# A change to a kernel

A Trainium2 kernel in raw Bass. Each change is traced through the code before it is run; then its result is given, and at the end why.

## The inputs

From the reference program:

~~~python
D_MODEL = 1024
BATCH = 1
SEQ = 256
DEPTH = 1
CHUNK = 64
Q_BLOCK = 128
HEAD_DIM = 64
D_MIX = D_MODEL
SB_HEADS = 8
SB_WIDTH = SB_HEADS * HEAD_DIM
RW_WIDTH = D_MIX - SB_WIDTH
RW_HEADS = RW_WIDTH // HEAD_DIM
DECAY_LORA = 64
AAA_LORA = 64
GATE_LORA = 128
RW_PROJ = 3 * RW_WIDTH + DECAY_LORA + AAA_LORA + GATE_LORA
PROJ_WIDTH = 3 * SB_WIDTH + RW_PROJ
D_FF = 2816
FFN_HALF = 0.5
RMS_EPS = 1e-6
LNX_EPS = 64e-5
GRID_W = 64
CTX_LEN = 256
EPS = 1e-6
N_HEADS = 8
HEAD_DIM_2 = D_MODEL // 16
QK_W = N_HEADS * 2 * HEAD_DIM_2
V_W = N_HEADS * 2 * HEAD_DIM_2
ATTN_SCALE = HEAD_DIM_2 ** -0.5
ROT_FREQS = HEAD_DIM_2 // 4
ROPE_BASE = 10000.0
LAMBDA_STD = 0.1
F_GROUPS = 4
F_GROUP_DIM = D_MODEL // 8
F_W = F_GROUPS * F_GROUP_DIM
Q_OFF = 0
K_OFF = Q_OFF + QK_W
V_OFF = K_OFF + QK_W
F_OFF = V_OFF + V_W
GA_OFF = F_OFF + F_W
GF_OFF = GA_OFF + D_MODEL
PROJ_W = GF_OFF + D_MODEL
N_GROUPS = 4
EXPERTS_PER_GROUP = 4
N_EXPERTS = N_GROUPS * EXPERTS_PER_GROUP
def setup_inputs(seed=0):
    out = dict(first_inputs(seed))
    for name, value in second_inputs(seed + 1).items():
        if name != "x":
            out[name + "_2"] = value
    return out
def setup_inputs(seed=0):
    import zlib
    import numpy as np
    out = dict(_drawn_inputs(seed))
    spreads = {}
    factors = {'sb_q_norm': 3.624,
     'sb_k_norm': 3.914,
     'rw_w2': 5.597,
     'rw_a0': 3.681,
     'rw_k_k': 4.615,
     'rw_k_a': 3.308,
     'rw_ln_w': 3.91,
     'rw_ln_b': 8.0,
     'norm_ffn2': 3.319,
     'b_mod_2': 3.524,
     'norm1_g_2': 8.0,
     'norm2_g_2': 6.545,
     'lam_q1_2': 64.0,
     'lam_k1_2': 64.0,
     'lam_q2_2': 5.192,
     'lam_k2_2': 4.702,
     'subln_g_2': 8.0,
     'b_router_group_2': 8.0,
     'b_router_expert_2': 8.0,
     'final_g_2': 8.106}
    for name, (base, spread) in spreads.items():
        noise = np.random.default_rng([zlib.crc32(name.encode()), seed]).standard_normal(out[name].shape)
        drawn = base * np.exp(spread * noise) if base else spread * noise
        out[name] = __import__('jax').numpy.asarray(drawn.astype(out[name].dtype))
    for name, factor in factors.items():
        out[name] = (out[name] * factor).astype(out[name].dtype)
    return out
~~~

## The kernel

This version passes the check below. Parts that the changes do not touch are left out, as marked.

~~~python
from contextlib import ExitStack
import numpy as np
import concourse.bass as bass
from concourse import mybir
P = 128
F32 = mybir.dt.float32
F32R = mybir.dt.float32r
U32 = mybir.dt.uint32
ACT = mybir.ActivationFunctionType
ALU = mybir.AluOpType
AX_X = mybir.AxisListType.X
T = 256
TT = T // P
D = 1024
KT = D // P
D_FF = 2816
FFC = D_FF // 256
# ... lines 18 to 109 left out
def build(nc, a, out):
    ctx = ExitStack()
    with ctx:
        shared = {
            "act_mix": [("tanh_w", 1), ("sig_g", 1), ("sig_w", 4), ("sig_a", 4), ("decays", 3), ("w_end", 1),
# ... lines 115 to 121 stand in the diff
                       ("gram_b", 4), ("gram_k", 4)],
            "pe_rms": [("sbo_ms", 2), ("y_mean", 2), ("y_var", 2)],
            "pe_tail": [("dft_1", 4), ("dft_2", 2), ("heads_ss", 4), ("logits", 1), ("places", 1), ("moe_sum", 1),
                        ("final_gain", 1)],
                        "dve_mix": [("cum", 2), ("kk_raw", 4), ("bonus_prod", 1), ("kk_unit", 1), ("b_bar", 1), ("k_bar", 1),
# ... lines 127 to 133 stand in the diff
                                  ("root", 2, ("n1", "n2", "n3", "ctx", "n4", "n5", "n6")),
                                  ("scaled", 2, ("n1", "n2", "n3", "ctx", "n4", "n5")),
                                  ("turned", 4, ("n1", "n2", "n3", "ctx", "n4", "n5")),
                                  ("cols_a", 4, ("n2", "ctx", "n4", "n5")),
                                  ("cols_v", 4, ("n2", "ctx", "n4", "n5")),
                                  ("hi", 8, ("n1", "n3")), ("lo", 8, ("n1", "n3")),
# ... lines 140 to 146 left out
        for group, events in shared.items():
            count = 0
            for name, n in events:
                base[name] = (group, count)
                count += n
        def S(name):
            group = base.get(name, (name, 0))[0]
            if group not in sems:
                sems[group] = ctx.enter_context(nc.semaphore(group))
            return sems[group]
        def W(name, n):
            before = base.get(name, (name, 0))[1]
            return S(name), n + before if before else n
        def sb(name, shape):
            return ctx.enter_context(nc.sbuf_tensor(name, shape, F32))
# ... lines 162 to 169 left out
        hall, hall_r = with_r("hall", [P, 2, KT, T])
        gb = sb("gb", [P, 2, D])
# ... lines 172 to 174 left out
        ps = ctx.enter_context(nc.psum_tensor("ps", [P, 8, 512], F32))
# ... lines 176 to 181 left out
        def A(blk, n=1024, off=0):
            return arena[:, blk * 1024 + off:blk * 1024 + off + n]
        def AR(blk, n=1024, off=0):
            return arena_r[:, blk * 1024 + off:blk * 1024 + off + n]
# ... lines 186 to 188 left out
        def slot(n):
            return ring[:, (n % RING) * SLOT:(n % RING + 1) * SLOT]
        def cols(n):
            return slot(n).rearrange("p (k n) -> p k n", k=KT)
# ... lines 193 to 199 stand in the diff
        def n_split(n):
            return n if n < N_WIN else n - (N_FFN2 - N_WIN)
        def hi_cols(n):
            return hi(n).rearrange("p (k n) -> p k n", k=KT)
        def lo_cols(n):
            return lo(n).rearrange("p (k n) -> p k n", k=KT)
        def hi_rows(n):
            return hi(n).rearrange("p (k n) -> p k n", k=2)
        def lo_rows(n):
            return lo(n).rearrange("p (k n) -> p k n", k=2)
# ... lines 210 to 212 left out
        norm_after = {"n2": ("x1_done", 4), "n3": ("x2_done", 4), "n4": ("x3_done", 4), "n5": ("x4_done", 4)}
        N_FFN1 = 0
        N_WIN = N_FFN1 + 3 * FFC
        N_WOUT = N_WIN + 13
        N_FFN2 = N_WOUT + 4
        N_WIN2 = N_FFN2 + 3 * FFC
        N_GATES = N_WIN2 + 14
        N_FO = N_WIN2 + 22
        N_AO = N_FO + 2
        N_O2 = N_AO + 4
        N_EXP = N_O2 + 4
# ... lines 224 to 235 left out
        wmod, wmod_2 = ([A(j, 2048).rearrange("p (k n) -> p k n", k=KT) for j in js] for js in ((0, 2), (4, 6)))
        mod_acc, mod_acc_2, ctx_acc = A(4, 4096), A(8, 2048), A(10, 2048)
        mod_prod = [A(2, 2048).rearrange("p (k n) -> p k n", k=KT)] * 2
        sg = A(19).rearrange("p (b n) -> p b n", b=2)
        hid, hid_lo, hid_hi = (m.rearrange("p (b f n) -> p b f n", b=2, f=2) for m in (A(20), AR(20), AR(12)))
# ... lines 241 to 261 left out
        mix = [tiles(26), tiles(2)]
# ... lines 263 to 274 left out
        both_hi, both_lo = AR(23, 4096).rearrange("p (c k n) -> p c k n", c=2, k=KT), hall_r
# ... lines 276 to 278 left out
        f_t, four_t = tiles(14), tiles(14)
        ga, gf = (A(j, 2048).rearrange("p (k n) -> p k n", k=8) for j in (15, 17))
        rope_raw, rope_sh = ([A(j + g, 512).rearrange("p (f n) -> p f n", f=2) for g in range(2)] for j in (19, 21))
        probs = [A(19 + j).rearrange("p (i n) -> p i n", i=2) for j in range(4)]
        att = [A(23 + j).rearrange("p (t n) -> p t n", t=TT) for j in range(2)]
        att_t = [tiles(j) for j in range(2)]
        heads = A(25, 2048).rearrange("p (h n) -> p h n", h=8)
# ... lines 286 to 295 stand in the diff
        pick, pick_g = (A(3, 256, j).rearrange("p (t n) -> p t n", t=TT) for j in (0, 256))
        pick_t = A(3, 256, 512).rearrange("p (t n) -> p t n", t=TT)
        pos_tab, gate_tab = A(4, 132), A(4, 132, 132)
        n_rounds = A(4, 1, 264)
# ... lines 300 to 302 left out
        def banks(b0):
            return ps[:, b0:b0 + 2, :].rearrange("p b (f n) -> p (b f) n", f=2)
# ... lines 305 to 313 left out
        def _(sp):
            def load(n, src, it=None, per=0):
                if n >= RING:
                    sp.wait_ge(*W("w_used", at(n - RING + 1, it, per)))
                view = slot(n).rearrange("p (k n) -> p k n", k=src.shape[1])
# ... lines 319 to 323 left out
            def ffn(n0, tag):
                def chunk(i, it=None):
                    load(n0 + n_gate(i), c256(tag + "_gate", at(i, it, 2)), it, 6)
                    load(n0 + n_up(i), c256(tag + "_up", at(i, it, 2)), it, 6)
                    if i >= 1:
                        load(n0 + n_down(i - 1), r256(tag + "_down", at(i - 1, it, 2)), it, 6)
# ... lines 330 to 336 left out
                load(n0 + n_down(FFC - 1), r256(tag + "_down", FFC - 1))
# ... lines 338 to 342 left out
            for c in range(4):
                load(N_WOUT + c, r256("w_out", c))
            ffn(N_FFN2, "ffn2")
            W2_ORDER = (4, 5, 6, 7, 0, 1, 2, 3) + tuple(range(8, 22))
            for j, c in enumerate(W2_ORDER):
                load(N_WIN2 + j, c256("w_in_2", c))
            for c in range(2):
                load(N_FO + c, w_four[:, :, c * 512:(c + 1) * 512])
            for c in range(4):
                load(N_AO + c, c256("w_attn_out_2", c))
            for c in range(4):
                load(N_O2 + c, r256("w_out_2", c))
# ... lines 355 to 373 left out
        def _(pool):
# ... lines 375 to 404 left out
            pool.wait_ge(*W("w_used", N_FFN1 + 3 * FFC))
# ... lines 406 to 425 left out
            pool.wait_ge(*W("w_used", N_FFN2))
            modulate("2", wmod_2, 4, 0, [(mod_prod, ctx_acc), (wmod_2, mod_acc_2)])
            pool.wait_ge(*W("x4_done", 4))
# ... lines 429 to 432 left out
        def _(pe):
            def weight(n, it=None, per=0):
                pe.wait_ge(*W(f"w_in_slot{n % RING}", at(16 * (n // RING + 1), it, 16 * per // RING)))
            def split_weight(n, it=None, per=0):
                pe.wait_ge(*W("w_lo", at(n_split(n) + 1, it, per)))
            def mm(out_, lhsT, rhs, start=True, stop=True, group=False):
                return pe.matmul(out_, lhsT, rhs, start=start, stop=stop, skip_group_check=group)
            def norm_transposes(tag, b0=0, src=None):
                for t in range(TT):
                    pe.wait_ge(*W(tag + "_scaled", t + 1))
                    for k in range(KT):
                        m = pe.transpose(ps[:, b0 + k // 2, (k % 2) * T + t * P:(k % 2) * T + (t + 1) * P],
                                         (xn if src is None else src)[:, t, k * P:(k + 1) * P], ident)
                        if t == TT - 1 and k % 2:
                            m.then_inc(S(tag + "_turned"), 1)
# ... lines 448 to 450 left out
            def mm3(out_, w, h, start=True, stop=True, group=False):
                for i, j in ((0, 0), (1, 0), (0, 1)):
                    m = pe.matmul(out_, w[i], h[j], start=start and i + j == 0, stop=stop and j == 1,
                                  skip_group_check=group)
                return m
            def ffn(n0, tag):
                def half(n, bank, it, first=False):
                    split_weight(n, it, 6)
                    for f in range(2):
                        for k in range(KT):
                            if first and f == 0:
                                pe.wait_ge(*W(tag_of_norm[tag] + "_lo", k + 1))
                            m = mm3(ps[:, bank, f * T:(f + 1) * T],
                                    [w[:, k, f * P:(f + 1) * P] for w in (hi_cols(n), lo_cols(n))],
                                    [h_hi[:, k, :], h_lo[:, k, :]], start=k == 0, stop=k == KT - 1)
                    m.then_inc(S("w_used"), 1)
                def down(i, it=None):
                    n = n0 + n_down(i)
                    split_weight(n, it, 6)
                    pe.wait_ge(*W(tag + "_hidden", at(i + 1, it, 2)))
                    for f in range(2):
                        for t in range(TT):
                            for h in range(2):
                                m = mm3(ps[:, 4 + 2 * t + h, :],
                                        [z[:, i % 2, f, t * P:(t + 1) * P] for z in (hid_hi, hid_lo)],
                                        [w[:, f, h * 512:(h + 1) * 512] for w in (hi_rows(n), lo_rows(n))],
                                        start=i == 0 and f == 0, stop=i == FFC - 1 and f == 1, group=True)
                    m.then_inc(S("w_used"), 1)
                def chunk(i, it=None):
                    if i >= 2:
                        pe.wait_ge(*W(tag + "_silu", at(i - 1, it, 2)))
                    half(n0 + n_gate(i), 2 * (i % 2), it, i == 0)
                    if i >= 2:
                        pe.wait_ge(*W(tag + "_hidden", at(i - 1, it, 2)))
                    half(n0 + n_up(i), 2 * (i % 2) + 1, it)
# ... lines 486 to 494 left out
                if n0 == N_FFN2:
                    pe.wait_ge(*W("mod_kept_2", 16))
                    pe.wait_ge(*W("f2_hidden", FFC))
# ... lines 498 to 504 stand in the diff
                        for t in range(TT):
                            for h in range(2):
                                m = mm(ps[:, 4 + 2 * t + h, :], lhs(2 * c + f)[:, t * P:(t + 1) * P],
                                       rows(n0 + c)[:, f, h * 512:(h + 1) * 512],
                                       start=c == 0 and f == 0, stop=c == 3 and f == 1, group=True)
                    m.then_inc(S("w_used"), 1)
# ... lines 511 to 515 left out
            norm_transposes("n1", 4)
# ... lines 517 to 533 left out
            norm_transposes("n2")
            normed("n2")
            h_t = hall[:, 1]
            def project(j, token_major=False):
                n = N_WIN + j
                weight(n)
                if j >= 4:
                    pe.wait_ge(*W("win_copied", j - 3))
                for f in range(2):
                    for k in range(KT):
                        if token_major:
                            m = mm(ps[:, j % 4, f * 256:(f + 1) * 256], h_t[:, k, f * P:(f + 1) * P],
                                   cols(n)[:, k, :], start=k == 0, stop=k == KT - 1)
                        else:
                            m = mm(ps[:, j % 4, f * T:(f + 1) * T], cols(n)[:, k, f * P:(f + 1) * P], h_t[:, k, :],
                                   start=k == 0, stop=k == KT - 1)
                m.then_inc(S("w_used"), 1)
            lora_w, lora_a, lora_g = small_w["w2"], small_w["a2"], small_w["g2"]
            def four(b0, f, sem):
                for k in range(4):
                    m = f(ps[:, b0 + k // 2, (k % 2) * T:(k % 2 + 1) * T], k)
                    if k % 2:
                        m.then_inc(S(sem), 1)
# ... lines 557 to 579 left out
            def by_token(src, b0, sem):
                for t in range(TT):
                    for k in range(4):
                        m = pe.transpose(ps[:, b0 + t, k * P:(k + 1) * P], src[:, k, t * P:(t + 1) * P], ident)
                    m.then_inc(S(sem), 1)
# ... lines 585 to 603 left out
            def gram(src, t, b0, sem):
                for h in range(8):
# ... lines 606 to 609 left out
                    if h % 4 == 3:
                        m.then_inc(S(sem), 1)
# ... lines 612 to 661 left out
            def inv(level, t, what):
                for h in range(8):
# ... lines 664 to 666 left out
                    for q in range(2):
                        half = slice(q * CH, (q + 1) * CH)
# ... lines 669 to 690 left out
            for c in range(NCH):
                t, base = c // 2, (c % 2) * CH
                rows_ = slice(base, base + CH)
# ... lines 694 to 726 left out
            pe.wait_ge(*W("y_kept", 4))
            four(4, lambda o, k: mm(o, head_mean, y_rw[:, k, :]), "y_mean")
            pe.wait_ge(*W("y_sq", 2))
# ... lines 730 to 736 stand in the diff
            pe.wait_ge(*W("mod_cols", 3))
            pe.wait_ge(*W("f2_hidden", FFC))
            norm_transposes("ctx", 0, ctx_x)
            def product(j, group, part=slice(0, 2)):
                n = N_WIN2 + j
                split_weight(n)
                if j >= 2:
                    pe.wait_ge(*W("w2_copied", j - 1))
                b0 = 2 * (j % 2)
                if group == "v":
                    for t in range(4):
                        for k in range(KT):
                            m = mm3(ps[:, b0 + t // 2, (t % 2) * 256:(t % 2 + 1) * 256],
                                    [z[:, t // 2, k, (t % 2) * P:(t % 2 + 1) * P] for z in (both_hi, both_lo)],
                                    [hi_cols(n)[:, k, :], lo_cols(n)[:, k, :]], start=k == 0, stop=k == KT - 1)
                else:
                    for f in range(2):
                        for k in range(KT):
                            if group == "k":
                                o = ps[:, b0 + f, part.start * T:part.stop * T]
                                h = [z[:, part, k, :] for z in (both_hi, both_lo)]
                            else:
                                o = ps[:, b0, f * T:(f + 1) * T]
                                h = [z[:, 1, k, :] for z in (both_hi, both_lo)]
                            m = mm3(o, [w[:, k, f * P:(f + 1) * P] for w in (hi_cols(n), lo_cols(n))], h,
                                    start=k == 0, stop=k == KT - 1)
                if part.stop == 2:
                    m.then_inc(S("w_used"), 1)
            pe.wait_ge(*W("ctx_lo", 1))
            for j in range(2):
                product(j, "k", slice(0, 1))
            norm_transposes("n4", 4)
            pe.wait_ge(*W("n4_lo", 1))
            for j in range(2):
                product(j, "k", slice(1, 2))
# ... lines 772 to 784 left out
            pe.wait_ge(*W("lam_prod", 1))
            mm(ps[:, 1, 0:2], ones, small[:, 34:36]).then_inc(S("lam_sum"), 1)
            def weights_by_key(h):
                for t in range(TT):
# ... lines 789 to 793 left out
                    m.then_inc(S("att_turned"), 1)
# ... lines 795 to 818 left out
            pe.wait_ge(*W("dft_mid", 4))
            dft_n = C("dft_n").rearrange("p (t c n) -> p t c n", t=TT, c=2)
            for g in range(4):
                for t in range(TT):
                    for c in range(2):
                        m = mm(ps[:, 2 + g // 2, (g % 2) * T:(g % 2 + 1) * T], dft_mid[:, t, g, c * P:(c + 1) * P],
                               dft_n[:, t, c, :], start=t == 0 and c == 0, stop=t == 1 and c == 1)
                if g % 2:
                    m.then_inc(S("dft_2"), 1)
            pe.wait_ge(*W("heads_sq", 2))
            for h in range(8):
# ... lines 830 to 856 stand in the diff
                for k in range(KT):
                    mm(ps[:, 0, 32 * t:32 * t + 20], hall[:, 1, k, t * P:(t + 1) * P], w_route[:, k, :],
                       start=k == 0, stop=False)
                m = mm(ps[:, 0, 32 * t:32 * t + 20], ones[0:1, :], row_f[:, 1024:1044], start=False)
# ... lines 861 to 870 left out
            pe.wait_ge(*W("x4_done", 4))
            for b in range(4):
                m = mm(ps[:, 4 + b, :], zero_blk, cst[:, 0:512], stop=False, group=True)
            m.then_inc(S("gathered"), 1)
            def scatter(i):
# ... lines 876 to 878 left out
                for t in range(TT):
                    for h in range(2):
                        m = mm(ps[:, 4 + 2 * t + h, :], pick_t[:, t, :], y_e[:, h * 512:(h + 1) * 512], start=False,
                               stop=False, group=True)
# ... lines 883 to 885 left out
            with pe.Fori(0, n_r * (E // 2)) as i:
                pe.wait_ge(*W("picked", i + 1))
                for k in range(KT):
# ... lines 889 to 896 left out
                for e in range(2):
                    for w in range(2):
                        for c in range(2):
                            n = N_EXP + 4 * e + 2 * w + c
                            weight(n, i, 12)
                            for k in range(KT):
                                m = mm(ps[e * SLOTS:(e + 1) * SLOTS, w, c * 256:(c + 1) * 256],
                                       h_sel[:, k, e * SLOTS:(e + 1) * SLOTS], cols(n)[:, k, :], start=k == 0,
                                       stop=k == KT - 1)
                            m.then_inc(S("w_used"), 1)
# ... lines 907 to 916 left out
                for e in range(2):
                    for c in range(2):
                        n = N_EXP + 8 + 2 * e + c
                        weight(n, i, 12)
                        for f in range(2):
                            for h in range(2):
                                m = mm(ps[e * SLOTS:(e + 1) * SLOTS, 2 + h, :],
                                       hs_t[:, 2 * c + f, e * SLOTS:(e + 1) * SLOTS],
                                       rows(n)[:, f, h * 512:(h + 1) * 512], start=c == 0 and f == 0,
                                       stop=c == 1 and f == 1, group=True)
                        m.then_inc(S("w_used"), 1)
            scatter(n_r * (E // 2)).then_inc(S("moe_sum"), 1)
            for h in range(2):
                m = mm(ps[:, h, :], ones[0:1, :], row_f[:, h * 512:(h + 1) * 512])
            m.then_inc(S("final_gain"), 1)
        @block.scalar
        def _(act):
            def f(out_, in_, func, **kw):
                return act.activation(out_, in_, func, **kw)
# ... lines 936 to 945 left out
            def norm_cols(tag, gain, shift=None, b0=0, c=1):
                for k in range(4, 8):
                    act.wait_ge(*W(tag + "_turned", k // 2 + 1))
                    f(hall[:, c, k, :], ps[:, b0 + k // 2, (k % 2) * T:(k % 2 + 1) * T], ACT.Identity,
                      scale=gain(k), bias=shift(k) if shift else 0.0).then_inc(S(tag + "_cols_a"), 1)
# ... lines 951 to 955 left out
            def split(n, it=None, per=0):
                act.wait_ge(*W(f"w_in_slot{n % RING}", at(16 * (n // RING + 1), it, 16 * per // RING)))
                if n >= HI_RING:
                    act.wait_ge(*W("w_used", at(n - HI_RING + 1, it, per)))
                f(hi(n), slot(n), ACT.Copy).then_inc(S("w_hi"), 1)
# ... lines 961 to 976 left out
            def ffn(n0, tag):
                def chunk(i, it=None):
                    act.wait_ge(*W("w_used", at(n0 + n_gate(i) + 1, it, 6)))
# ... lines 980 to 992 left out
            for g in range(2):
                for h in range(2):
                    bank = 1 + h if g == 0 else (3 if h == 0 else 0)
                    act.wait_ge(*W("gates_summed", 2 * g + h + 1))
                    f(gb[:, g, h * 512:(h + 1) * 512], ps[:, bank, :], ACT.Copy).then_inc(S("gates_kept"), 1)
# ... lines 998 to 1002 left out
            def copy_out(j):
                act.wait_ge(*W("w_used", N_WIN + j + 1))
# ... lines 1005 to 1015 left out
                f(o, bank, ACT.Copy).then_inc(S("win_copied"), 1)
# ... lines 1017 to 1036 left out
            f(w_end, w_in_.rearrange("p k (c n) -> p k c n", n=CH)[:, :, :, CH - 1], ACT.Copy).then_inc(
# ... lines 1038 to 1041 left out
            for h in range(2):
                act.wait_ge(*W("lora_g", h + 1))
                f(g_rw[:, 2 * h:2 * h + 2, :], ps[:, 4 + h, :].rearrange("p (f n) -> p f n", f=2),
                  ACT.Copy).then_inc(S("g_copied"), 1)
# ... lines 1046 to 1057 left out
            for t in range(TT):
                act.wait_ge(*W("b_turned", t + 1))
                f(b_tok[:, t, :], ps[:, 4 + t, :], ACT.Copy).then_inc(S("b_tok"), 1)
# ... lines 1061 to 1067 left out
            for t in range(TT):
                act.wait_ge(*W("k_turned", t + 1))
                f(k_tok[:, t, :], ps[:, 6 + t, :], ACT.Copy).then_inc(S("k_tok"), 1)
# ... lines 1071 to 1102 left out
            for level in range(6):
                for t in range(TT):
# ... lines 1105 to 1109 left out
                    f(inv_x[:, 8 * t:8 * t + 8, :], ps[:, t, :].rearrange("p (i n) -> p i n", n=CH),
                      ACT.Copy).then_inc(S("x_kept"), 1)
            for c in range(NCH):
# ... lines 1113 to 1115 left out
                f(rhs_z[rows_, c % 2, :], ps[rows_, 0, :], ACT.Copy).then_inc(S("rhs_kept"), 1)
                act.wait_ge(*W("rec_y", c + 1))
                f(y_rw[:, :, c * CH:(c + 1) * CH], ps[:, 2 + c % 2, 0:256].rearrange("p (k n) -> p k n", k=4),
                  ACT.Copy).then_inc(S("y_kept"), 1)
# ... lines 1120 to 1126 left out
            for n in range(HI_RING):
                split(N_FFN2 + n)
# ... lines 1129 to 1137 left out
            def mod(j, k):
                return modc[:, 8 * j + k:8 * j + k + 1]
            def high(c, tag):
                act.wait_ge(*W(tag + "_cols_v", 4))
                act.wait_ge(*W(tag + "_cols_a", 4))
                f(both_hi[:, c], hall[:, c], ACT.Copy).then_inc(S(tag + "_high"), 1)
            split(N_WIN2)
            act.wait_ge(*W("mod_cols", 3))
            norm_cols("ctx", lambda k: mod(5, k), lambda k: mod(4, k), 0, 0)
            high(0, "ctx")
            split(N_WIN2 + 1)
            norm("n4")
            split(N_WIN2 + 2)
            norm_cols("n4", lambda k: mod(1, k), lambda k: mod(0, k), 4)
            high(1, "n4")
            halves = lambda b: ps[:, b, :].rearrange("p (f n) -> p f n", f=2)
            for j in range(22):
                act.wait_ge(*W("w_used", N_WIN2 + j + 1))
                b0 = 2 * (j % 2)
                if j < 4:
                    f(k_all[:, 2 * j:2 * j + 2, 0:T], ps[:, b0:b0 + 2, 0:T], ACT.Copy)
                if j < 8:
                    if j >= 2:
                        act.wait_ge(*W("roped", j - 1))
                    f(rope_raw[j % 2], ps[:, b0:b0 + 2, T:2 * T] if j < 4 else halves(b0),
                      ACT.Copy).then_inc(S("w2_copied"), 1)
                elif j < 12:
                    f(v_all[:, :, (j - 8) * 256:(j - 7) * 256], banks(b0), ACT.Copy).then_inc(S("w2_copied"), 1)
                else:
                    o = f_t if j < 14 else ga if j < 18 else gf
                    first = 2 * ((j - 12) % 2 if j < 14 else (j - 14) % 4)
                    f(o[:, first:first + 2, :], halves(b0), ACT.Copy).then_inc(S("w2_copied"), 1)
                if j + HI_RING < 22:
                    if j + HI_RING == 14:
                        act.wait_ge(*W("roped", 8))
                    split(N_WIN2 + j + HI_RING)
# ... lines 1174 to 1183 left out
            def keep_head(h):
                act.wait_ge(*W("att_o", h + 1))
                f(heads[:, h, :], ps[:, 1, 0:T], ACT.Copy).then_inc(S("heads_kept"), 1)
# ... lines 1187 to 1189 left out
            for h in range(8):
                if h + 1 < 8:
                    attend(h + 1)
                for t in range(TT):
                    act.wait_ge(*W("att_turned", 2 * h + t + 1))
                    if h >= 2 and t == 0:
                        act.wait_ge(*W("att_o", h - 1))
                    f(att_t[h % 2][:, :, t * P:(t + 1) * P], ps[:, 2 + t, :].rearrange("p (k n) -> p k n", k=4),
                      ACT.Copy).then_inc(S("att_t"), 1)
                if h:
                    keep_head(h - 1)
            keep_head(7)
            act.dma_start(w_route[:, :, 0:4], a["w_router_group_2"].rearrange("(k p) n -> p k n", p=P)).then_inc(
                S("route_in"), 16)
# ... lines 1204 to 1209 stand in the diff
                    f(dft_mid[:, t, 2 * g:2 * g + 2, :], halves(4 + 2 * t + g), ACT.Copy).then_inc(S("dft_mid"), 1)
            act.wait_ge(*W("heads_kept", 8))
            for j in range(2):
                f(heads_sq[:, 4 * j:4 * j + 4, :], heads[:, 4 * j:4 * j + 4, :], ACT.Square).then_inc(
                    S("heads_sq"), 1)
            for g in range(2):
                act.wait_ge(*W("dft_2", g + 1))
# ... lines 1217 to 1231 stand in the diff
            f(rt(9, 2), rt(8, 2), ACT.Exp).then_inc(S("route_exp"), 1)
            act.wait_ge(*W("y_kept_v", 1))
            act.sem_inc(S("y_kept_a"), 1)
            act.wait_ge(*W("rounds", 1))
            n_r = act.value_load(n_rounds[0:1, 0:1].bitcast(U32), min_val=1, max_val=4)
            with act.Fori(0, n_r * (E // 2)) as i:
                act.wait_ge(*W("gathered", i * 2 + 3))
                for k in range(4, 8):
                    f(h_sel[:, k, :], ps[:, 1, (k - 4) * P:(k - 3) * P], ACT.Identity, scale=mod(3, k),
                      bias=mod(2, k)).then_inc(S("h_sel_a"), 1)
                for e in range(2):
                    half = slice(e * SLOTS, (e + 1) * SLOTS)
                    act.wait_ge(*W("w_used", i * 12 + (N_EXP + 4 * e + 2)))
                    f(hs[half, :], ps[half, 0, :], ACT.Silu).then_inc(S("hs_silu"), 1)
                act.wait_ge(*W("hs_turned", i + 1))
                f(hs_t, ps[:, 2, :].rearrange("p (k n) -> p k n", k=4), ACT.Copy).then_inc(S("hs_t"), 1)
                act.wait_ge(*W("w_used", i * 12 + (N_EXP + 12)))
                f(y_e[:, 0:512], ps[:, 2, :], ACT.Copy).then_inc(S("y_kept_a"), 1)
            act.wait_ge(*W("x5_done", 4))
            for t in range(TT):
                f(gated[:, t, :], x[:, t, :], ACT.Square, accum_out=ssum[:, t:t + 1]).then_inc(S("n6_ss"), 1)
# ... lines 1253 to 1256 left out
        def _(v):
            steps = [0]
            def link(ins):
                steps[0] += 1
                ins.then_inc(S("v_step"), 1)
                v.wait_ge(*W("v_step", steps[0]))
# ... lines 1263 to 1269 left out
            def split(n, it=None, per=0):
                v.wait_ge(*W("w_hi", at(n_split(n) + 1, it, per)))
                tt(lo(n), slot(n), hi(n), ALU.subtract).then_inc(S("w_lo"), 1)
            def norm_cols_lo(tag, gain):
                for k in range(KT):
                    v.wait_ge(*W(tag + "_hi", (k // 2 + 1) * 2))
                    stt(h_lo[:, k, :], ps[:, 4 + k // 2, (k % 2) * T:(k % 2 + 1) * T], gain(k), h_hi[:, k, :],
                        ALU.mult, ALU.subtract).then_inc(S(tag + "_lo"), 1)
            def norm_cols(tag, gain, shift=None, b0=0, c=1):
                for k in range(4):
                    v.wait_ge(*W(tag + "_turned", k // 2 + 1))
                    src = ps[:, b0 + k // 2, (k % 2) * T:(k % 2 + 1) * T]
                    o = hall[:, c, k, :]
                    if shift:
                        m = ts(o, src, gain(k), shift(k), ALU.mult, ALU.add)
                    else:
                        m = ts(o, src, gain(k), None, ALU.mult)
                    m.then_inc(S(tag + "_cols_v"), 1)
            def add_rows(tag, used, scale):
                v.wait_ge(*W("w_used", used))
                for t in range(TT):
                    for h in range(2):
                        s = slice(h * 512, (h + 1) * 512)
                        stt(x[:, t, s], ps[:, 4 + 2 * t + h, :], scale, x[:, t, s], ALU.mult, ALU.add).then_inc(
                            S(tag), 1)
            def products(tag, j, it=None):
                v.wait_ge(*W(f"wmod_in{j % 2}_{tag}", at(16 * (j // 2 + 1), it, 16 * MOD_PER_IT[tag] // 2)))
                w = (wmod if tag == "1" else wmod_2)[j % 2]
                if tag == "2":
                    if j:
                        v.wait_ge(*W("mod_kept_2", at(2 * j - 1, it, 2 * MOD_PER_IT[tag])))
                    for k in range(KT):
# ... lines 1302 to 1305 left out
                for k in range(KT):
# ... lines 1307 to 1310 left out
            def ffn(n0, tag):
                def chunk(i, it=None):
# ... lines 1313 to 1315 left out
                    v.wait_ge(*W("w_used", at(n0 + n_up(i) + 1, it, 6)))
                    v.wait_ge(*W(tag + "_silu", at(i + 1, it, 2)))
                    if i >= 2:
                        v.wait_ge(*W("w_used", at(n0 + n_down(i - 2) + 1, it, 6)))
# ... lines 1320 to 1326 left out
                    tt(h_low, h, h_high, ALU.subtract).then_inc(S(tag + "_hidden"), 1)
# ... lines 1328 to 1380 left out
            tt(sig_w, cum, sig_w, ALU.subtract).then_inc(S("cum"), 1)
# ... lines 1382 to 1431 left out
            for sem, ab, rb, b0 in (("gram_b", ab_t, rb_t, 0), ("gram_k", ak_t, rk_t, 4)):
                for j in range(4):
                    v.wait_ge(*W(sem, j + 1))
                    src = ps[:, b0 + j, :].rearrange("p (i w n) -> p i w n", w=2, n=CH)
                    for w, o, mask in ((0, ab, "strict"), (1, rb, "incl")):
                        tt(o[:, 4 * j:4 * j + 4, :], src[:, :, w, :],
                           C(mask).unsqueeze(1).broadcast_to([P, 4, CH]), ALU.mult).then_inc(S(sem + "_masked"), 1)
# ... lines 1439 to 1487 left out
            for j in range(2):
                v.wait_ge(*W("y_mean", j + 1))
                tt(y_c[:, 2 * j:2 * j + 2, :], y_rw[:, 2 * j:2 * j + 2, :],
                   ps[:, 4 + j, :].rearrange("p (f n) -> p f n", f=2), ALU.subtract).then_inc(S("y_centred"), 1)
# ... lines 1492 to 1498 left out
            tt(mix[1], y_n, g_rw, ALU.mult).then_inc(S("rw_out"), 1)
# ... lines 1500 to 1512 left out
            split(N_WIN2)
            add_rows("x3_done", N_FFN2 + 3 * FFC, 0.5)
            def mod(j, k):
                return modc[:, 8 * j + k:8 * j + k + 1]
            l0 = VEC_AT["lam_q1_2"][0]
            tt(small[:, 34:36], vec[:, l0:l0 + 2], vec[:, l0 + 2:l0 + 4], ALU.mult).then_inc(S("lam_prod"), 1)
            ts(small[:, 44:45], V("subln_g_2"), 1.0 - LAM_INIT, None, ALU.mult).then_inc(S("head_gain"), 1)
            v.wait_ge(*W("mod_cols", 3))
            def low(c, tag):
                v.wait_ge(*W(tag + "_high", 1))
                tt(both_lo[:, c], hall[:, c], both_hi[:, c], ALU.subtract).then_inc(S(tag + "_lo"), 1)
            norm_cols("ctx", lambda k: mod(5, k), lambda k: mod(4, k), 0, 0)
            low(0, "ctx")
            split(N_WIN2 + 1)
            norm_rows("n4")
            split(N_WIN2 + 2)
            norm_cols("n4", lambda k: mod(1, k), lambda k: mod(0, k), 4)
# ... lines 1530 to 1532 left out
            for j in range(8):
                if j:
                    split(N_WIN2 + j + 2)
# ... lines 1536 to 1554 left out
            for j in range(10, 22):
                split(N_WIN2 + j)
# ... lines 1557 to 1562 left out
            def combine(n):
# ... lines 1564 to 1568 left out
                if n >= 4:
                    v.wait_ge(*W("att_turned", n - 3))
# ... lines 1571 to 1576 left out
            v.wait_ge(*W("lam_exp", 1))
            link(tt(small[:, 45:46], small[:, 33:34], small[:, 32:33], ALU.subtract))
            link(ts(small[:, 45:46], small[:, 45:46], -LAM_INIT, None, ALU.add))
            for n in range(16):
# ... lines 1581 to 1586 stand in the diff
                v.wait_ge(*W("heads_root", 2 * j + 2))
                hr = heads_rms[:, 4 * j:4 * j + 4, :]
# ... lines 1589 to 1605 stand in the diff
                    v.wait_ge(*W("w_used", used))
# ... lines 1607 to 1617 stand in the diff
            b16 = lambda m: m.unsqueeze(2).broadcast_to([P, TT, 16])
            b4 = lambda m: m.unsqueeze(2).broadcast_to([P, TT, 4])
            rev16 = C("rev").unsqueeze(1).broadcast_to([P, TT, 16])
            rev4 = C("rev")[:, 0:4].unsqueeze(1).broadcast_to([P, TT, 4])
# ... lines 1622 to 1632 left out
            tt(r4(6), r4(0), b4(r1(2)), ALU.subtract).then_inc(S("route_max"), 1)
# ... lines 1634 to 1637 left out
            link(ts(rt(11, 8), rt(3, 8), 1.0, BIG, ALU.subtract, ALU.mult))
# ... lines 1639 to 1644 left out
            tt(r1(8), r1(15), r1(12), ALU.subtract).then_inc(S("route_diff"), 1)
# ... lines 1646 to 1658 left out
            link(ts(rt(21), rt(4), 1.0, 1e6, ALU.subtract, ALU.mult))
# ... lines 1660 to 1675 left out
            def build_picks(i):
                for t in range(TT):
                    for e in range(2):
                        p_ = pos_tab[:, bass.ds(i * 4 + (2 * e + t), 1)]
                        g_ = gate_tab[:, bass.ds(i * 4 + (2 * e + t), 1)]
                        s = slice(e * SLOTS, (e + 1) * SLOTS)
# ... lines 1682 to 1689 left out
            with v.Fori(0, n_r * (E // 2)) as i:
                v.wait_ge(*W("gathered", i * 2 + 2))
                for k in range(4):
                    ts(h_sel[:, k, :], ps[:, 0, k * P:(k + 1) * P], mod(3, k), mod(2, k), ALU.mult,
                       ALU.add).then_inc(S("h_sel_v"), 1)
                for e in range(2):
                    half = slice(e * SLOTS, (e + 1) * SLOTS)
                    v.wait_ge(*W("w_used", i * 12 + (N_EXP + 4 * e + 4)))
                    v.wait_ge(*W("hs_silu", i * 2 + (e + 1)))
                    tt(hs[half, :], hs[half, :], ps[half, 1, :], ALU.mult).then_inc(S("hs"), 1)
                v.wait_ge(*W("pick_turned", i + 1))
                v.tensor_copy(pick_t, ps[:, 3, 0:T].rearrange("p (t n) -> p t n", t=TT)).then_inc(S("pick_t"), 1)
# ... lines 1702 to 1708 stand in the diff
                link(v.reciprocal(rstd[:, t:t + 1], rstd[:, t:t + 1]))
                stt(xn[:, t, :].rearrange("p (b n) -> p b n", b=2), x[:, t, :].rearrange("p (b n) -> p b n", b=2),
                    rstd[:, t:t + 1], ps[:, 0:2, :], ALU.mult, ALU.mult).then_inc(S("final"), 1)
def kernel(**inputs):
# ... lines 1713 to 1725 left out
~~~

## The check

Each version is built for the chip and then run in the instruction-level simulator with its race detector on. The run must end, and the outputs must be finite and agree with the reference within bounds. A version can fail by a data race, a semaphore race, a deadlock, NaN or inf, wrong values, a read of memory that it has not written, or a refusal by the build. The simulator fills memory that was never written with NaN and refuses most reads of bytes that still belong to an earlier tile.

## Change 1, to the kernel above

~~~diff
--- before.py
+++ after.py
@@ -115,7 +115,7 @@
                         ("kk_sq", 1), ("g_copied", 2), ("kk_norm", 1), ("q_sq", 1), ("b_tok", 2), ("k_sq", 1),
                         ("q_root", 1), ("k_tok", 2), ("k_root", 1)],
             "act_rms": [("sbo_sq", 2), ("sbo_root", 1), ("y_sq", 2), ("y_root", 1)],
-            "act_tail": [("dft_mid", 4), ("heads_sq", 2), ("four_t", 2), ("heads_root", 4), ("gates_sig", 2),
+            "act_tail": [("dft_mid", 4), ("heads_sq", 2), ("heads_root", 4), ("gates_sig", 2), ("heads_hi", 2), ("y_mix_hi", 4),
                          ("route_exp", 2)],
             "pe_mix": [("lora_w", 2), ("lora_a", 2), ("lora_g", 2), ("kk_ms", 2), ("bonus_sum", 2),
                        ("v_turned", 2), ("b_turned", 2), ("k_turned", 2), ("q_ms", 2), ("k_ms", 2),
@@ -127,7 +127,7 @@
                         ("arz", 4), ("bonus_v", 1), ("v_tok", 4), ("qz", 2), ("kn", 1), ("gram_b_masked", 8),
                         ("gram_k_masked", 8)],
             "dve_out": [("sb_out", 4), ("y_centred", 2), ("rw_out", 1)],
-            "dve_tail": [("lam_prod", 1), ("head_gain", 1), ("heads_normed", 2), ("y_four", 2), ("y_mix", 4),
+            "dve_tail": [("lam_prod", 1), ("head_gain", 1), ("y_four", 2), ("y_mix", 4),
                          ("route_max", 1), ("route_diff", 1), ("chosen", 1), ("tables", 10), ("rounds", 1)],
         }
         for what, count, tags in (("ss", 2, ("n1", "n2", "n3", "ctx", "n4", "n5", "n6")),
@@ -193,7 +193,8 @@
         def rows(n):
             return slot(n).rearrange("p (k n) -> p k n", k=2)
         def hi(n):
-            blocks = (15, 13, 17) if n < N_WIN2 else (15, 0, 17) if n < N_GATES else (19, 0, 21)
+            blocks = (15, 13, 17) if n < N_WIN2 else (15, 0, 17) if n < N_GATES else (
+                (19, 0, 21) if n < N_FO else (11, 21, 6))
             return AR(blocks[n % HI_RING], SLOT)
         def lo(n):
             return ring_r[:, (n % RING) * SLOT:(n % RING + 1) * SLOT]
@@ -286,10 +287,13 @@
         heads_sq = A(23, 2048).rearrange("p (h n) -> p h n", h=8)
         heads_rms = A(19, 2048).rearrange("p (h n) -> p h n", h=8)
         dft_mid = A(2, 2048).rearrange("p (t g n) -> p t g n", t=TT, g=4)
+        four_hi, four_lo = (AR(j).rearrange("p (k n) -> p k n", k=4) for j in (13, 14))
+        heads_hi, heads_lo, y_mix_hi, y_mix_lo = (AR(j, 2048).rearrange("p (k n) -> p k n", k=8)
+                                                  for j in (23, 25, 2, 4))
         y_mix = A(4, 2048).rearrange("p (k n) -> p k n", k=8)
         gated = A(6, 2048).rearrange("p (t n) -> p t n", t=TT)
         SLOTS = 64
-        w_route, row_f = A(9, 160).rearrange("p (k n) -> p k n", k=KT), A(10, 1044)[0:1, :]
+        w_route, row_f = A(9, 160).rearrange("p (k n) -> p k n", k=KT), A(9, 1044, 160)[0:1, :]
         h_sel = A(0).rearrange("p (k n) -> p k n", k=KT)
         hs, hs_t = A(1, 512), A(1, 512, 512).rearrange("p (k n) -> p k n", k=4)
         y_e = A(2)
@@ -498,7 +502,7 @@
                     mod_columns(0, mod_acc_2)
                     mod_columns(32, ctx_acc).then_inc(S("mod_sums"), 1)
                 down(FFC - 1)
-            def out_rows(n0, lhs, tag):
+            def out_rows(n0, lhs):
                 for c in range(4):
                     weight(n0 + c)
                     for f in range(2):
@@ -730,7 +734,7 @@
             four(6, lambda o, k: mm(o, head_mean, sq[:, k, :]), "y_var")
             pe.wait_ge(*W("rw_out", 1))
             pe.wait_ge(*W("y_centred", 2))
-            out_rows(N_WOUT, lambda k: mix[k // 4][:, k % 4, :], "wout")
+            out_rows(N_WOUT, lambda k: mix[k // 4][:, k % 4, :])
             norm_transposes("n3", 4)
             ffn(N_FFN2, "f2")
             pe.wait_ge(*W("ctx_scaled", 2))
@@ -830,27 +834,41 @@
                 m = mm(ps[:, 4 + h // 2, (h % 2) * T:(h % 2 + 1) * T], ones, heads_sq[:, h, :])
                 if h % 2:
                     m.then_inc(S("heads_ss"), 1)
-            pe.wait_ge(*W("four_t", 2))
+            pe.wait_ge(*W("four_lo", 2))
             pe.wait_ge(*W("heads_kept", 8))
             for c in range(2):
-                weight(N_FO + c)
-                w = slot(N_FO + c).rearrange("p (k n) -> p k n", k=4)
+                split_weight(N_FO + c)
+                w = [z.rearrange("p (k n) -> p k n", k=4) for z in (hi(N_FO + c), lo(N_FO + c))]
                 for m_ in range(4):
                     for k in range(4):
-                        m = mm(ps[:, 2 * c + m_ // 2, (m_ % 2) * T:(m_ % 2 + 1) * T], w[:, k, m_ * P:(m_ + 1) * P],
-                               four_t[:, k, :], start=k == 0, stop=k == 3)
+                        m = mm3(ps[:, 2 * c + m_ // 2, (m_ % 2) * T:(m_ % 2 + 1) * T],
+                                [z[:, k, m_ * P:(m_ + 1) * P] for z in w], [four_hi[:, k, :], four_lo[:, k, :]],
+                                start=k == 0, stop=k == 3)
                 m.then_inc(S("w_used"), 1)
-            pe.wait_ge(*W("heads_normed", 2))
             for c in range(4):
-                weight(N_AO + c)
+                n = N_AO + c
+                split_weight(n)
                 for f in range(2):
                     for k in range(KT):
-                        m = mm(ps[:, 4 + c, f * T:(f + 1) * T], cols(N_AO + c)[:, k, f * P:(f + 1) * P],
-                               heads[:, k, :], start=k == 0, stop=k == KT - 1)
+                        if c == 0 and f == 0:
+                            pe.wait_ge(*W("heads_lo", k // 4 + 1))
+                        m = mm3(ps[:, 4 + c, f * T:(f + 1) * T],
+                                [w[:, k, f * P:(f + 1) * P] for w in (hi_cols(n), lo_cols(n))],
+                                [heads_hi[:, k, :], heads_lo[:, k, :]], start=k == 0, stop=k == KT - 1)
                 m.then_inc(S("w_used"), 1)
-            pe.wait_ge(*W("y_mix", 4))
-            out_rows(N_O2, lambda k: y_mix[:, k, :], "o2")
-            norm_transposes("n5")
+            for c in range(4):
+                n = N_O2 + c
+                split_weight(n)
+                pe.wait_ge(*W("y_mix_lo", c + 1))
+                for f in range(2):
+                    for t in range(TT):
+                        for h in range(2):
+                            m = mm3(ps[:, 2 * t + h, :],
+                                    [y[:, 2 * c + f, t * P:(t + 1) * P] for y in (y_mix_hi, y_mix_lo)],
+                                    [w[:, f, h * 512:(h + 1) * 512] for w in (hi_rows(n), lo_rows(n))],
+                                    start=c == 0 and f == 0, stop=c == 3 and f == 1, group=True)
+                m.then_inc(S("w_used"), 1)
+            norm_transposes("n5", 4)
             normed("n5")
             pe.wait_ge(*W("route_in", 48))
             for t in range(TT):
@@ -1204,6 +1222,8 @@
             act.dma_start(w_route[:, :, 4:20], a["w_router_expert_2"].rearrange("(k p) n -> p k n", p=P)).then_inc(
                 S("route_in"), 16)
             act.dma_start(row_f, a["rows"][:, 0:1044]).then_inc(S("route_in"), 16)
+            split(N_FO)
+            act.wait_ge(*W("att_turned", 16))
             for t in range(TT):
                 for g in range(2):
                     act.wait_ge(*W("dft_1", 2 * t + g + 1))
@@ -1217,15 +1237,30 @@
                 if g == 0:
                     act.wait_ge(*W("dft_mid", 4))
                 f(four_t[:, 2 * g:2 * g + 2, :], halves(2 + g), ACT.Copy).then_inc(S("four_t"), 1)
+                act.wait_ge(*W("four_t", g + 1))
+                f(four_hi[:, 2 * g:2 * g + 2, :], four_t[:, 2 * g:2 * g + 2, :], ACT.Copy).then_inc(S("four_hi"), 1)
             act.wait_ge(*W("att_a", 16))
+            split(N_FO + 1)
             for j in range(4):
                 act.wait_ge(*W("heads_ss", j + 1))
                 f(heads_rms[:, 2 * j:2 * j + 2, :], halves(4 + j), ACT.Sqrt, scale=1.0 / P,
                   bias=EPS_COL).then_inc(S("heads_root"), 1)
             for m in (gf, ga):
                 f(m, m, ACT.Sigmoid).then_inc(S("gates_sig"), 1)
+            for n in range(N_AO, N_O2):
+                split(n)
+                if n == N_AO:
+                    for j in range(2):
+                        s4 = slice(4 * j, 4 * j + 4)
+                        act.wait_ge(*W("heads_normed", j + 1))
+                        f(heads_hi[:, s4, :], heads[:, s4, :], ACT.Copy).then_inc(S("heads_hi"), 1)
+            for c in range(4):
+                s2 = slice(2 * c, 2 * c + 2)
+                split(N_O2 + c)
+                act.wait_ge(*W("y_mix", c + 1))
+                f(y_mix_hi[:, s2, :], y_mix[:, s2, :], ACT.Copy).then_inc(S("y_mix_hi"), 1)
             norm("n5")
-            norm_cols("n5", lambda k: mod(3, k), lambda k: mod(2, k))
+            norm_cols("n5", lambda k: mod(3, k), lambda k: mod(2, k), 4)
             act.wait_ge(*W("route_max", 1))
             f(rt(7, 8), rt(6, 8), ACT.Exp).then_inc(S("route_exp"), 1)
             act.wait_ge(*W("route_diff", 1))
@@ -1581,6 +1616,12 @@
                 combine(n)
                 if n + 2 < 16:
                     row_max(n + 2)
+            split(N_FO)
+            for g in range(2):
+                v.wait_ge(*W("four_hi", g + 1))
+                tt(four_lo[:, 2 * g:2 * g + 2, :], four_t[:, 2 * g:2 * g + 2, :], four_hi[:, 2 * g:2 * g + 2, :],
+                   ALU.subtract).then_inc(S("four_lo"), 1)
+            split(N_FO + 1)
             v.wait_ge(*W("heads_kept", 8))
             v.wait_ge(*W("head_gain", 1))
             for j in range(2):
@@ -1589,17 +1630,30 @@
                 link(v.reciprocal(hr, hr))
                 ho = heads[:, 4 * j:4 * j + 4, :]
                 stt(ho, ho, small[:, 44:45], hr, ALU.mult, ALU.mult).then_inc(S("heads_normed"), 1)
+                if j:
+                    split(N_AO)
+                v.wait_ge(*W("heads_hi", j + 1))
+                tt(heads_lo[:, 4 * j:4 * j + 4, :], ho, heads_hi[:, 4 * j:4 * j + 4, :], ALU.subtract).then_inc(
+                    S("heads_lo"), 1)
             v.wait_ge(*W("gates_sig", 2))
             for c in range(2):
                 v.wait_ge(*W("w_used", N_FO + c + 1))
                 tt(y_mix[:, 4 * c:4 * c + 4, :], gf[:, 4 * c:4 * c + 4, :], banks(2 * c), ALU.mult).then_inc(
                     S("y_four"), 1)
+            split(N_AO + 1)
+            split(N_AO + 2)
             for c in range(4):
                 s2 = slice(2 * c, 2 * c + 2)
+                if c == 0:
+                    split(N_AO + 3)
                 v.wait_ge(*W("w_used", N_AO + c + 1))
                 link(tt(ga[:, s2, :], ga[:, s2, :], ps[:, 4 + c, :].rearrange("p (f n) -> p f n", f=2), ALU.mult))
                 tt(y_mix[:, s2, :], y_mix[:, s2, :], ga[:, s2, :], ALU.add).then_inc(S("y_mix"), 1)
-            def add_gated(tag, gate, used=None, sem=None):
+                split(N_O2 + c)
+                v.wait_ge(*W("y_mix_hi", c + 1))
+                tt(y_mix_lo[:, s2, :], y_mix[:, s2, :], y_mix_hi[:, s2, :], ALU.subtract).then_inc(
+                    S("y_mix_lo"), 1)
+            def add_gated(tag, gate, b0, used=None, sem=None):
                 if sem:
                     v.wait_ge(*W(sem, 1))
                 else:
@@ -1607,11 +1661,11 @@
                 for t in range(TT):
                     for h in range(2):
                         s = slice(h * 512, (h + 1) * 512)
-                        link(tt(gated[:, t, s], ps[:, 4 + 2 * t + h, :], gb[:, gate, s], ALU.mult))
+                        link(tt(gated[:, t, s], ps[:, b0 + 2 * t + h, :], gb[:, gate, s], ALU.mult))
                         tt(x[:, t, s], x[:, t, s], gated[:, t, s], ALU.add).then_inc(S(tag), 1)
-            add_gated("x4_done", 0, N_O2 + 4)
+            add_gated("x4_done", 0, 0, N_O2 + 4)
             norm_rows("n5")
-            norm_cols("n5", lambda k: mod(3, k), lambda k: mod(2, k))
+            norm_cols("n5", lambda k: mod(3, k), lambda k: mod(2, k), 4)
             r16 = lambda j: rt(j).rearrange("p (t e) -> p t e", t=TT)
             r4 = lambda j: rt(j, 8).rearrange("p (t e) -> p t e", t=TT)
             r1 = lambda j: rt(j, 2)
@@ -1702,7 +1756,7 @@
                 build_picks(i + 1)
                 v.wait_ge(*W("w_used", i * 12 + (N_EXP + 12)))
                 v.tensor_copy(y_e[:, 512:1024], ps[:, 3, :]).then_inc(S("y_kept_v"), 1)
-            add_gated("x5_done", 1, sem="moe_sum")
+            add_gated("x5_done", 1, 4, sem="moe_sum")
             v.wait_ge(*W("final_gain", 1))
             for t in range(TT):
                 v.wait_ge(*W("n6_root", t + 1))
~~~

### Trace

1. Hunks in order.
 - `act_tail`: `four_t` leaves; `heads_hi` (2) and `y_mix_hi` (4) enter after `gates_sig`.
 - `dve_tail`: `heads_normed` leaves.
 - `hi`: from `N_FO` on, blocks (11, 21, 6).
 - New views: `four_hi` 13, `four_lo` 14, `heads_hi` 23-24, `heads_lo` 25-26, `y_mix_hi` 2-3, `y_mix_lo` 4-5. `row_f` moves to block 9 offset 160.
 - `out_rows` loses its tag argument, in definition and call.
 - PE: `N_FO`, `N_AO` and `N_O2` products become `mm3`; the last goes to banks 0-3, and the n5 transposes to banks 4-7.
 - ACT: splits 105 to 114, an `att_turned` wait, high copies, n5 columns from bank 4.
 - DVE: splits, low parts, `add_gated` with `b0`.

2. Numbers. FFC is 11, so `N_WIN` 33, `N_FFN2` 50, `N_WIN2` 83, `N_GATES` 97, `N_FO` 105, `N_AO` 107, `N_O2` 111, `N_EXP` 115. The block choice `(15, 13, 17)` has three entries, indexed by `n % HI_RING`, so the ring is 3. Hence hi(105)=11, 106=21, 107=6, 108=11, 109=21, 110=6, 111=11, 112=21, 113=6, 114=11. Each takes two blocks. `n_split(105)` is 88, directly after 104's 87; ACT and DVE both split 105 to 114 in order, so `w_hi` and `w_lo` keep one count per tile.

3. Does the change of block table break the ring wait? `split(105)` waits `w_used` 103, but `split(106)` puts its data where hi(104) was and waits only for 104. ACT has already waited `N_WIN2 + j + 1` with j=21, which is 105, so tile 104 is consumed. From 108 on, old and new blocks agree: 108 waits for 106 (tile 105 used), 110 for 108 (tile 107 used), 114 for 112 (tile 111 used).

4. Who owned the new hi blocks? Block 21 held `probs[2:4]`; `act.wait_ge(*W("att_a", 16))` stands before `split(N_FO + 1)`. Blocks 11-12 are written after `keep_head(7)`, whose `att_o` 8 wait follows the last attention product on PE. Blocks 6-7 come later still. The placement of `k_all`, `v_all` and `q` is left out, but all of those are dead after `att_o` 8. The old `row_f`, 1044 floats from block 10, reached 20 floats into block 11; the new one spans block 9 offset 160 to block 10 offset 180, clear of `w_route` (160 floats) and of block 11. Whether `rt` lies in that range is not printed.

5. Four-path. ACT writes `four_t` in 14, waits `four_t` g+1, writes `four_hi` in 13; DVE waits `four_hi` g+1 and writes `four_lo` over 14. The old `f_t` there is dead: ACT waited `dft_mid` 4, which follows all of `dft_1`. PE waits `four_lo` 2 before writing banks 0-3, so ACT's reads of banks 2 and 3 have ended, and bank 1's last reader is covered by `heads_kept` 8. The slot view has 4 × 512 = 2048 columns, matching hi and lo.

6. Heads. `heads_hi` overwrites `heads_sq`. PE read that for `heads_ss`, and ACT waited all four before its roots. `heads_lo` over `heads` waits `heads_hi`. Does PE write banks 4-7 too early, now that `heads_normed` 2 is no longer waited first? Its first write to bank 4 needs `heads_lo` 1, then `heads_normed` 1, then `heads_root` 2: the bank 4 read is over. At k=4 it needs `heads_lo` 2, hence `heads_root` 4, before banks 5 to 7 are touched.

7. Y. `y_mix_hi` overwrites `dft_mid`, whose readers ended at `dft_2` 2, which ACT waited. For c=0, O2 opens banks 0-3, which DVE read for `y_four`. PE waits `y_mix_lo` 1; this needs `y_mix_hi` 1, for which ACT waited `y_mix` 1. In `dve_tail`, `y_mix` stands after `y_four` (2), so that wait includes both `y_four` increments. Bank reads are ordered before the new writes.

8. Cycle search. ACT: 105, `dft_mid`, four, 106, roots, gates, 107, `heads_hi`, 108, 109, 110, 111, then y parts. DVE at j=0 waits `heads_hi` 1; ACT needs `heads_normed` 1, already issued, and `w_used` 105 for split 107. DVE splits 107 before `heads_hi` 2. Split 108 on ACT needs tile 105 used, and PE has `w_lo` 105 and `four_lo` by then. PE's AO c=0 needs tile 107's low part, given before DVE waits on gates. DVE splits 108 and 109, then 110; ACT's 110 needs tile 107 used, which is possible.
 c=0: DVE waits `w_used` 108, increments `y_mix`, waits hi 111; ACT's 111 needs tile 108 used, whose low part exists. c=1: 112 needs tile 109 used, low part present. c=2: 113 needs 110, present. c=3: 114 needs tile 111 used, whose low part and `y_mix_lo` 1 were made in c=0. No cycle. SP's load waits `n - RING + 1`; nothing in it runs behind these, though RING's value is unprinted.

9. Grouped semaphores. ACT increments `act_tail` as `dft_mid`, `heads_sq`, `heads_root`, `gates_sig`, `heads_hi`, `y_mix_hi`, `route_exp`: the list's order. DVE's remaining order also matches. `four_t`, `heads_normed`, `four_hi`, `four_lo`, `heads_lo` and `y_mix_lo` have their own names, six more in all. The Trainium skill's overview gives 256 semaphores per NeuronCore; the present total cannot be formed from the printed lines.

10. Accumulation. `mm3` sets start only on its (0,0) term, and the two halves in one bank run one after the other for FO and AO. O2 keeps one group per bank over c and f, with start only at c=0, f=0. The Trainium skill's PSUM page says a start clears the bits of the whole bank; no other group is open there.

11. Tail. `add_gated` reads `b0 + 2t + h`: 0-3 for x4 after `w_used` 115, and 4-7 for x5 after `moe_sum`. `gated` at 6-7 overlaps hi(113), consumed by then. The n5 transposes in 4-7 wait `n5_scaled`, behind x4. Both `norm_cols("n5", …, 4)` calls match. Logits write bank 0 after x4's reads; the zeroing products in 4-7 follow logits that read all of `hall[:, 1]`, so the n5 columns must be complete. The body of `normed` is not printed. `pos_tab`, `pick` and `y_e` reuse blocks 2-4 after O2.

12. Operands: high copies and in-place low subtracts follow the form of `split`, SBUF to SBUF on ACT and DVE, with F32R views for PE. All partitions match.

13. Weighing: no fault found. The riskiest new access is O2's opening of banks 0-3, closed by `act.wait_ge(*W("y_mix", c + 1))` counting `y_four` in its group. What remains is unprinted layout and semaphore total. The forecast is a pass.

Verdict before the run: it passes the check (chance of passing: 83 in 100).

### Result

The version passed the check.

## Why change 1 passed

A near version failed with a data race:

~~~text
PsumBankConflict: PSUM bank conflict (core 0): PE WRITE(ps) and the earlier DVE READ(ps) both use PSUM bank 5, partitions 0-31, and nothing orders them: the earlier instruction is DVE instruction #771 and engine PE is only synchronized with DVE instructions through #770.
Prior Instruction I-8419 : DVE TensorTensor wait:S[w_used]>=109 out=[dt.float32@arena_set+15872:[[27648, 128], [1, 512]]] in=[dt.float32@arena_set+15872:[[27648, 128], [1, 512]], dt.float32@ps_set+2560:[[4096, 128], [1, 512]]] op=AluOpType.mult  update:S[v_step]++1
[cut]
~~~

From that version to this one (the hunks that bear on the fault; 3 others are left out):

~~~diff
--- before.py
+++ after.py
@@ -864,10 +864,10 @@
                     for t in range(TT):
                         for h in range(2):
-                            m = mm3(ps[:, 4 + 2 * t + h, :],
+                            m = mm3(ps[:, 2 * t + h, :],
                                     [y[:, 2 * c + f, t * P:(t + 1) * P] for y in (y_mix_hi, y_mix_lo)],
                                     [w[:, f, h * 512:(h + 1) * 512] for w in (hi_rows(n), lo_rows(n))],
                                     start=c == 0 and f == 0, stop=c == 3 and f == 1, group=True)
                 m.then_inc(S("w_used"), 1)
-            norm_transposes("n5")
+            norm_transposes("n5", 4)
             normed("n5")
             pe.wait_ge(*W("route_in", 48))
@@ -1662,9 +1662,9 @@
                     for h in range(2):
                         s = slice(h * 512, (h + 1) * 512)
-                        link(tt(gated[:, t, s], ps[:, 4 + 2 * t + h, :], gb[:, gate, s], ALU.mult))
+                        link(tt(gated[:, t, s], ps[:, b0 + 2 * t + h, :], gb[:, gate, s], ALU.mult))
                         tt(x[:, t, s], x[:, t, s], gated[:, t, s], ALU.add).then_inc(S(tag), 1)
-            add_gated("x4_done", 0, N_O2 + 4)
+            add_gated("x4_done", 0, 0, N_O2 + 4)
             norm_rows("n5")
-            norm_cols("n5", lambda k: mod(3, k), lambda k: mod(2, k))
+            norm_cols("n5", lambda k: mod(3, k), lambda k: mod(2, k), 4)
             r16 = lambda j: rt(j).rearrange("p (t e) -> p t e", t=TT)
             r4 = lambda j: rt(j, 8).rearrange("p (t e) -> p t e", t=TT)
~~~

The easiest place to break is the first O2 product. PE begins it after `pe.wait_ge(*W("y_mix_lo", c + 1))` with c=0, while DVE still has to read the `N_AO` results for c=1, 2 and 3 in banks 5, 6 and 7. What keeps it right is the target `ps[:, 2 * t + h, :]`, banks 0-3. Their last DVE reads are the two `y_four` multiplies. DVE's `y_mix` increment follows both, and ACT's `y_mix_hi` and DVE's `y_mix_lo` follow that.

The near version wrote `ps[:, 4 + 2 * t + h, :]`. For c=0, t=0, h=1 that is bank 5. The message names DVE's TensorTensor waiting `w_used` >= 109, reading `ps_set+2560` (5 × 512) and `arena_set+15872` (block 15, offset 512). That is the `ga` multiply for c=1. PE was synchronised only through #770. The PE instruction is not named; it is likely the O2 matmul.

In the passing version banks 4-7 are next written by `norm_transposes("n5", 4)`, behind `n5_scaled` and so behind `x4_done`. `add_gated("x4_done", 0, 0, N_O2 + 4)` reads the moved sums. The deciding rule, that something must order two engines on one PSUM bank, comes from the message; the Trainium skill's PSUM page likewise asks for a semaphore guard by bank × quadrant.

The trace in hindsight. The forecast was right. Step 7 decided it: `y_mix_lo` 1 leads back to `y_mix` 1 (value 5 in `dve_tail`, after 1 + 1 + 2), so both `y_four` reads of banks 0-3 are over. It did not say that banks 4-7 would have failed at that point; step 11 put their reuse behind x4. One clause is false: step 6 says that ACT waited all four `heads_ss` before its roots. The loop waits `heads_ss` j+1 before root j only; all four have been waited by the time ACT writes `heads_hi`, which is what the overwrite of `heads_sq` needs, so the conclusion stands. Step 4 rested on left-out placements of `k_all`, `v_all` and `q`; step 8 on the unprinted `RING`; step 11 on the unprinted body of `normed`. Step 5 said nothing about bank 0's earlier readers. The pass settles these for the simulator, along with step 4's doubt about `rt` and step 9's about the semaphore total; no chip run is shown.

To carry over. When a wait for a whole stage is split into per-chunk waits, list the PSUM banks whose later chunks another engine still has to read, and check that the next product's writes avoid them or wait for the last read.
